# A change to a kernel

A Trainium2 kernel in Tile. Each change is traced through the code before it is run; then its result is given, and at the end why.

## The inputs

From the reference program:

~~~python
D_MODEL = 1024
BATCH = 1
SEQ = 256
DEPTH = 2
GRID_W = 64
CTX_LEN = 256
NORM_EPS = 1e-6
FFN_DIM = 4 * D_MODEL
HEAD_DIM = 64
RWKV_DIM = D_MODEL // 2
RWKV_HEADS = RWKV_DIM // HEAD_DIM
DECAY_LORA = 64
AAA_LORA = 64
GATE_LORA = 128
RWKV_COLS = 3 * RWKV_DIM + DECAY_LORA + AAA_LORA + GATE_LORA
RWKV_GN_EPS = 64e-5
DIFF_V = 2 * HEAD_DIM
DIFF_HEADS = (D_MODEL // 2) // DIFF_V
DIFF_QK = DIFF_HEADS * 2 * HEAD_DIM
DIFF_COLS = 2 * DIFF_QK + DIFF_HEADS * DIFF_V
HYB_IN = RWKV_COLS + DIFF_COLS
MIX_WIDTH = RWKV_DIM + DIFF_HEADS * DIFF_V
Q_BLOCK = 128
ROPE_BASE = 10000.0
ROPE_AXIS = HEAD_DIM // 2
D_INNER = 2 * D_MODEL
SSD_HEAD_DIM = 64
SSD_HEADS = D_INNER // SSD_HEAD_DIM
SSD_GROUPS = 8
SSD_HPG = SSD_HEADS // SSD_GROUPS
D_STATE = 128
CONV_W = 5
CONV_DIM = D_INNER + 2 * SSD_GROUPS * D_STATE
SSD_IN = D_INNER + CONV_DIM + SSD_HEADS
CHUNK = 128
N_EVEN = (DEPTH + 1) // 2
N_ODD = DEPTH // 2
kernel_name = "hybrid_rwkv7_diffattn_ssd_dit"
~~~

The reference program's inputs, by name, type and shape:

~~~text
x: float32 [1, 256, 1024]
c: float32 [1, 1024]
ctx: float32 [1, 256, 1024]
c_ctx: float32 [1024]
ada_w: float32 [2, 1024, 6144]
ada_b: float32 [2, 6144]
norm1_g: float32 [2, 1024]
norm2_g: float32 [2, 1024]
mlp_w1: float32 [2, 1024, 4096]
mlp_w2: float32 [2, 4096, 1024]
hy_w_in: float32 [1, 1024, 3328]
hy_w_out: float32 [1, 1024, 1024]
rwkv_mu: float32 [1, 1792]
rwkv_w0: float32 [1, 2, 512]
rwkv_w_up: float32 [1, 2, 64, 512]
rwkv_a0: float32 [1, 2, 512]
rwkv_a_up: float32 [1, 2, 64, 512]
rwkv_g_up: float32 [1, 128, 512]
rwkv_k_k: float32 [1, 512]
rwkv_k_a: float32 [1, 512]
rwkv_r_k: float32 [1, 8, 64]
rwkv_ln_w: float32 [1, 512]
rwkv_ln_b: float32 [1, 512]
diff_lq1: float32 [1, 64]
diff_lk1: float32 [1, 64]
diff_lq2: float32 [1, 64]
diff_lk2: float32 [1, 64]
diff_subln_g: float32 [1, 128]
ssd_w_in: float32 [1, 1024, 6176]
ssd_conv_w: float32 [1, 5, 4096]
ssd_conv_b: float32 [1, 4096]
ssd_dt_bias: float32 [1, 2, 32]
ssd_a_log: float32 [1, 2, 32]
ssd_d: float32 [1, 32]
ssd_norm_g: float32 [1, 2048]
ssd_w_out: float32 [1, 2048, 1024]
norm_f_g: float32 [1024]
~~~

## The kernel

This version passes the check below. Parts that the changes do not touch are left out, as marked.

~~~python
from contextlib import ExitStack
from itertools import chain, islice
import concourse.bass as bass
import concourse.tile as tile
from concourse import mybir
F32 = mybir.dt.float32
F32R = mybir.dt.float32r
I32 = mybir.dt.int32
AF = mybir.ActivationFunctionType
ALU = mybir.AluOpType
AX = mybir.AxisListType
PSUM = bass.MemoryType.PSUM
DRAM = bass.MemoryType.DRAM
ADD, SUB, MUL, MIN, MAX = ALU.add, ALU.subtract, ALU.mult, ALU.min, ALU.max
D = 1024
T = 256
NT = 512
EPS = 1e-6
GN_EPS = 64e-5
LAM0 = 0.8 - 0.6
NEG_E = -0.6065306597126334
PK = {}
# ... lines 23 to 30 left out
NPK = _o
def _cols(spec):
    d, o = {}, 0
    for n, w in spec:
        d[n] = (o, w)
        o += w
    return d, o
CT, NCT = _cols((("id", 128), ("ones", 128), ("bones", 128), ("mf", 128), ("mb", 128), ("cm", 256)))
CA, NCA = _cols((("perm", 128), ("cos", 256), ("sin", 256)))
CS, NCS = _cols((("trif", 128), ("trib", 128), ("strf", 128), ("strb", 128)))
def build(ctx: ExitStack, tc, xT, cT, pk_d, ct_d, ca_d, cs_d, lora_d, gup_d, cb_d, ada_w, adaT, w_in, w_out, w1, w2,
# ... lines 42 to 44 left out
    def dump(name, ap):
        if dbg is not None and name in dbg:
            nc.sync.dma_start(out=dbg[name], in_=ap)
    const = ctx.enter_context(tc.tile_pool(name="const", bufs=1))
    main = ctx.enter_context(tc.tile_pool(name="main", bufs=1))
    gen = ctx.enter_context(tc.tile_pool(name="gen", bufs=2))
    cm = ExitStack()
    mid = cm.enter_context(tc.tile_pool(name="mid", bufs=1, side="right"))
    dram = ctx.enter_context(tc.tile_pool(name="dram", bufs=1, space=DRAM))
    def ps_pools(stack, *bufs, names=("mm", "g", "ch")):
        for n, b in zip(names, bufs):
            PS[n] = stack.enter_context(tc.tile_pool(name=f"ps_{n}", bufs=b, space=PSUM, reuse_waits="tile"))
    PS = {}
    def mm(o, l, r, start=True, stop=True):
        pe.matmul(o, lhsT=l, rhs=r, start=start, stop=stop)
    def tt(o, a, b, op):
        dve.tensor_tensor(o, a, b, op)
    def ts(o, a, s1, op0, s2=None, op1=None):
        if op1 is None:
            dve.tensor_scalar(o, a, s1, None, op0)
        else:
            dve.tensor_scalar(o, a, s1, s2, op0, op1)
    def stt(o, a, s, b, op0, op1):
        dve.scalar_tensor_tensor(o, a, s, b, op0, op1)
    def actf(o, i, f, scale=1.0, bias=0.0, **kw):
        act.activation(out=o, in_=i, func=f, scale=scale, bias=bias, **kw)
    def psm(shape, name="mm"):
        return PS["mm"].tile(shape, F32, name=name, tag="mm")
    def psg(shape, name="g"):
        return PS["g"].tile(shape, F32, name=name, tag="g")
    def psc(shape, name="ch"):
        return PS["ch"].tile(shape, F32, name=name, tag="ch")
    pk = const.tile([128, NPK], F32, name="pk")
    nc.sync.dma_start(out=pk, in_=pk_d)
    ct = const.tile([128, 256], F32, name="ct")
    nc.sync.dma_start(out=ct, in_=ct_d[:, 0:256])
    def PV(n):
        o, w = PK[n]
        return pk[:, o:o + w]
    ident, ones = ct[:, 0:128], ct[:, 128:256]
    def rsqrt(x, scale, eps, n, tag):
        y, xh, t = (gen.tile([128, n], F32, name="nw_" + k, tag=tag + k) for k in "yxt")
# ... lines 87 to 100 left out
    def w_raw_tile(shape):
        return wpool.tile(shape, F32, name="wraw", tag="raw", bufs=3)
    def w_raw(view, shape, q=nc.sync):
        r = w_raw_tile(shape)
        q.dma_start(out=r, in_=view)
        return r
    def w_split(raw, shape, eng=dve, cp=False):
        h = wpool.tile(shape, F32R, name="wh", tag="wh", bufs=3)
        l = wpool.tile(shape, F32R, name="wl", tag="wl", bufs=3)
        if cp:
            pool.tensor_copy(h, raw)
        else:
            actf(h, raw, AF.Copy)
        eng.tensor_tensor(l, raw, h.bitcast(F32), SUB)
        return h, l
    def kview(w):
        return w.rearrange("(p j) n -> p j n", j=8)
    def fview(w):
        return w.rearrange("(j p) n -> p j n", p=128)
    def w_tiles(view, c0, n, eng=dve, npool=0, ncp=0):
        for b in range(0, n, 128):
            w = min(128, n - b)
            yield w_split(w_raw(view[:, :, c0 + b:c0 + b + w], [128, 8, w]), [128, 8, w],
                          pool if b < 128 * npool else eng, b < 128 * ncp)
    def gemm(ps, wt, rh, rl, n0, n1, k0=0, start=True, stop=True):
        h, l = wt
        for k in range(8):
            st, sp = start and k == 0, stop and k == 7
            mm(ps, h[:, k], rh[:, k0 + k, n0:n1], st, False)
            mm(ps, h[:, k], rl[:, k0 + k, n0:n1], False, False)
            mm(ps, l[:, k], rh[:, k0 + k, n0:n1], False, sp)
    csil = const.tile([128, 8, 32], F32, name="csil")
    cth = const.tile([128, 16], F32, name="cth")
# ... lines 134 to 137 left out
    mods = [const.tile([128, 6, 2, 8], F32, name=f"mods{l}") for l in range(2)]
    def ada(jobs, alloc, w, ahead=3, q=None):
        tiles = [(l, m, j, c) for l, m in jobs for j in range(8) for c in range(0, D, w)]
        raws = []
        n = w // 8
        def load():
            if tiles:
                l, m, j, c = tiles.pop(0)
                r = alloc([128, w], "araw")
                (nc.sync if q is None else q).dma_start(
                    out=r, in_=ada_w.rearrange("(p j) n -> p j n", j=8)[:, j, m * D + c:m * D + c + w])
                raws.append(r)
        for _ in range(ahead):
            load()
        for l, m in jobs:
# ... lines 153 to 161 left out
            row = gen.tile([128, 2, 128], F32, name="adarow", tag="adarow", bufs=1)
# ... lines 163 to 169 left out
    def ada_rows(jobs, p, bufs, ahead, q, W):
        cb = p.tile([128, 2, D], F32, name="cb")
# ... lines 172 to 180 left out
        tiles = [(l * 6 + m - 5, j, c) for l, m, _ in jobs for j in range(8) for c in range(0, D, W)]
        raws = []
        def load():
            if tiles:
                m, j, c = tiles.pop(0)
                raws.append(p.tile([128, W], F32, name="arow", tag="arow", bufs=bufs))
                q.dma_start(out=raws[-1], in_=adaT[m][:, j, c:c + W])
# ... lines 188 to 190 left out
        for l, m, ns in jobs:
            sums = gen.tile([128, 2, 8, n], F32, name="asum", tag="asum", bufs=1)
# ... lines 193 to 203 left out
            b = PK["adab"][0] + 48 * l + m * 8
            tt(o, sums[:, 0:ns, :, 0], pk[:, b:b + 8].unsqueeze(1).to_broadcast([128, ns, 8]), ADD)
    def run(*gs):
        while True:
            for g, n in gs:
                for _ in range(n):
                    if next(g, g) is g and g is gs[0][0]:
                        return
    def norm_acc(p, n):
        return [p.tile([128, T], F32, name=f"acc{n}"), None, 0]
    def norm_add(acc, x):
        a, _, n = acc
        acc[2] += 1
        if n == 0:
            actf(a, x, AF.Square)
        else:
            sq = gen.tile([128, T], F32, name="sq", tag="sq" if n < 7 else "nap", bufs=2)
            actf(sq, x, AF.Square)
            if n < 7:
                tt(a, a, sq, ADD)
            else:
                acc[1] = sq
    def norm_rstd(acc):
        ps = psg([128, 2], "nps")
        for i, a in enumerate(acc[0:2]):
            for q in range(2):
                mm(ps[:, q:q + 1], a[:, q * 128:q * 128 + 128], ones[:, 0:1], i == 0 and q == 0, i == 1 and q == 1)
        r = rsqrt(ps, 1.0 / D, EPS, 2, "nr")
        pb = psg([128, T], "npb")
        for q in range(2):
            mm(pb[:, q * 128:q * 128 + 128], r[:, q:q + 1].to_broadcast([128, 128]), ident)
        return pb
    def norm(x, accs, l, gname, m_sh, m_sc, hh, hl, ss, eng=dve):
        g = PV(gname)[:, l * 8:l * 8 + 8]
        pbs, gs = {}, {}
        for s in ss:
            pbs[s] = norm_rstd(accs[s])
            gs[s] = gen.tile([128, 8], F32, name="gs", tag="gs", bufs=2)
            stt(gs[s], mods[l][:, m_sc, s], 1.0, g, ADD, MUL)
        for j in range(8):
            yield
            for s in ss:
                c = slice(s * T, s * T + T)
                t = gen.tile([128, T], F32, name="nap", tag="nap", bufs=2)
# ... lines 248 to 251 left out
    def halloc():
        hh = main.tile([128, 8, NT], F32R, name="hh", tag="hh")
        hl = main.tile([128, 8, NT], F32R, name="hl", tag="hl")
        return hh, hl
    def residual(ps, x, l, m, j, accs=None, dst=None, ss=None):
        dst = dst or x
        for i, s in enumerate(ss or range(len(x))):
            stt(dst[s][:, j], ps[:, i * T:i * T + T], mods[l][:, m, s, j:j + 1], x[s][:, j], MUL, ADD)
            if accs is not None:
                norm_add(accs[s], dst[s][:, j])
    E2 = [slice(0, 64), slice(64, 128)]
    Q = lambda d, b: slice(64 * d + 32 * b, 64 * d + 32 * b + 32)
    with ExitStack() as c1:
# ... lines 265 to 267 left out
        reg = c1.enter_context(tc.tile_pool(name="reg", bufs=1))
        cr = reg.tile([128, NCT - 256], F32, name="cr")
        def CV(n):
            o, w = CT[n]
            return cr[:, o - 256:o - 256 + w]
        def r4(shape, name):
            return reg.tile(shape, F32, name=name, tag="r4", bufs=6)
        wv = kview(w_in)
        todo, ready = [], []
        def w_unit():
            w_ahead(3)
            return ready.pop(0)
        def w_ahead(n):
            while todo and len(ready) < n:
                v, c, k, eng = todo.pop(0)
                r, h, l = (reg.tile([128, 4, 128], dt, name=nm, tag=nm, bufs=b)
                           for nm, dt, b in (("rw", F32, 3), ("rh", F32R, 3), ("rl", F32R, 3)))
                nc.sync.dma_start(out=r, in_=v[:, k:k + 4, c:c + 128])
                actf(h, r, AF.Copy)
                eng.tensor_tensor(l, r, h.bitcast(F32), SUB)
                ready.append((h, l))
        def unit(ps, ah, al, k0, start, stop, c=slice(0, NT), wt=None):
            h, l = wt or w_unit()
            for k in range(4):
                mm(ps, h[:, k], ah[:, k0 + k, c], start and k == 0, False)
                mm(ps, h[:, k], al[:, k0 + k, c], False, False)
                mm(ps, l[:, k], ah[:, k0 + k, c], False, stop and k == 3)
        def in_half(ps, i):
            unit(ps, hh, hl, 4 * i, i == 0, i == 1)
        def enqueue(v, cols, ks=(0, 4), engs=(pool,)):
            todo.extend((v, c, k, engs[i % len(engs)]) for i, c in enumerate(cols) for k in ks)
        for k in (0, 4):
            enqueue(wv, [1536, 512], (k,), (dve,))
        enqueue(wv, [0, 1024], (0, 4), (dve,))
        for hp in range(1, 4):
            enqueue(wv, [512 + 128 * hp, 128 * hp, 1024 + 128 * hp], (0, 4), (dve,))
        enqueue(wv, [1664], (0, 4), (dve,))
        for hd in range(4):
            enqueue(wv, [1792 + 512 * i + 128 * hd for i in range(3)])
        def split(src, hi, lo):
            actf(hi, src, AF.Copy)
            tt(lo, src, hi.bitcast(F32), SUB)
        with tc.tile_pool(name="x0", bufs=1) as xp:
            x0 = [xp.tile([128, 8, T], F32, name=f"x0{s}") for s in range(2)]
# ... lines 312 to 314 left out
            araw = lambda sh, n: r4(sh, n) if next(i) % 3 else xp.tile(sh, F32, name=n, tag="araw", bufs=3)
# ... lines 316 to 319 left out
            for s in range(2):
# ... lines 321 to 326 left out
                gs[s] = gen.tile([128, 8], F32, name="gs", tag="gs", bufs=2)
                stt(gs[s], mods[0][:, 1, s], 1.0, PV("n1")[:, 0:8], ADD, MUL)
            for j in range(8):
                for s in range(2):
                    c = slice(s * T, s * T + T)
                    t = gen.tile([128, T], F32, name="nap", tag="nap", bufs=2)
# ... lines 333 to 339 left out
        mixd = dram.tile([128, 8, NT], F32, name="mixd")
        bond = [dram.tile([128, 4, T], F32, name=f"bond{i}") for i in range(2)]
        gated = dram.tile([128, 4, NT], F32, name="gated")
        vtd = dram.tile([NT, 512], F32, name="vtd")
        ard = dram.tile([128, 2, 4, 512], F32, name="ard")
        bkd = dram.tile([128, 4, 1024], F32, name="bkd")
        scr = [[dram.tile([128, 1024], F32, name=f"{n}scr{i}") for n in "LZY"] for i in range(2)]
        def ar_tile(p, name):
            return p.tile([128, 2, 4, 4, 2, 64], F32, name="AR", tag=name)
        def bk_tile(p, name):
            return p.tile([128, 4, 4, 4, 64], F32, name="BK", tag=name)
        R1, R0 = dict(AR=ar_tile(mid, "ar"), BK=bk_tile(mid, "bk")), {}
        for i, R in enumerate((R0, R1)):
            R["PC"] = reg.tile([128, 2, 4, 4], F32, name=f"PC{i}")
            R["TT"] = reg.tile([128, 4, 8, 64], F32, name=f"TT{i}")
        def rwkv_T(R, s, eng):
            L_, Z_, Y_ = scr[s]
            TT = R["TT"]
# ... lines 358 to 365 left out
            Z = r4([128, 32, 32], "Z")
            zf = Z.rearrange("p a b -> p (a b)")
            pool.memset(zf, 0.0)
            pool.memset(zf[:, 0:1024:33], 1.0)
            yield
            for q in range(31):
                n, m = 31 - q, q + 1
                tb = reg.tile([128, 256], F32, name="tb", tag="tb", bufs=1)
                t3 = tb[:, 0:n * m].rearrange("p (a b) -> p a b", b=m)
                eng.tensor_tensor(t3, Lp[:, q, q + 1:32].unsqueeze(2).to_broadcast([128, n, m]),
                                  Z[:, q, 0:m].unsqueeze(1).to_broadcast([128, n, m]), MUL)
                eng.tensor_tensor(Z[:, q + 1:32, 0:m], Z[:, q + 1:32, 0:m], t3, SUB)
                yield
# ... lines 379 to 382 left out
            ZX = r4([128, 4, 8, 32], "ZX")
# ... lines 384 to 400 left out
            for c2 in range(2):
# ... lines 402 to 409 left out
                actf(TT[Q(1, 1), c_, :, 0:32], xp_[Q(1, 1)], AF.Copy, scale=-1.0)
                pool.memset(TT[Q(0, 1), c_, :, 0:32], 0.0)
                pool.memset(TT[Q(1, 0), c_, :, 32:64], 0.0)
            yield
        nc.sync.dma_start(out=cr, in_=ct_d[:, 256:NCT])
        ca = reg.tile([128, NCA], F32, name="ca")
        nc.sync.dma_start(out=ca, in_=ca_d)
        with tc.tile_pool(name="prep", bufs=1) as pp:
            def ring(name, shape, bufs):
                return pp.tile(shape, F32, name=name, tag=name, bufs=bufs)
            lora = pp.tile([128, 1024], F32, name="lora")
            nc.sync.dma_start(out=lora, in_=lora_d)
            gup = pp.tile([128, 512], F32, name="gup")
            nc.sync.dma_start(out=gup, in_=gup_d)
            sm = pp.tile([128, 60], F32, name="sm")
# ... lines 425 to 434 left out
            wda = pp.tile([128, NT], F32, name="wda")
            sg = pp.tile([128, NT], F32, name="sg")
            e1s = [pp.tile([128, 2, 4, 66], F32, name=f"e1{i}") for i in range(2)]
            for e in e1s:
                e = e.rearrange("p d c t -> p (d c) t")
                pool.memset(e[:, :, 0:1], 1.0)
                pool.memset(e[:, :, 65:66], 1.0)
            rot = [0]
            def bank():
                rot[0] += 1
                return PS["x"].tile([128, NT], F32, name="inps", tag="x") if rot[0] % 3 == 0 else psm([128, NT], "inps")
            def shiftmix(n, o, ps=None):
                if ps is None:
                    ps = bank()
                    in_half(ps, 0)
                    yield
                    in_half(ps, 1)
                p3 = lambda a: a.rearrange("p (s t) -> p s t", s=2)
                actf(o, ps, AF.Identity, scale=mu1[:, n:n + 1])
                for i, j in ((slice(0, T - 1), slice(1, T)), (slice(1, T), slice(0, T - 1))):
                    stt(p3(o)[:, :, j], p3(ps)[:, :, i], muh[:, n:n + 1], p3(o)[:, :, j], MUL, ADD)
            def kk_norm(hp, k):
# ... lines 457 to 464 left out
                for q in range(4):
                    for e in range(2):
                        mm(kb[E2[e], q * 128:q * 128 + 128], rn[:, 2 * q + e:2 * q + e + 1].to_broadcast([128, 64]),
                           ident)
                kk2 = ring("kk2", [128, NT], 2)
# ... lines 470 to 472 left out
            def v_tok(hp, v):
                vp = psg([128, 4, 128], "vp")
                for q in range(4):
                    pe.transpose(vp[:, q], v[:, q * 128:q * 128 + 128], ident)
                vt = ring("vtk", [128, 4, 128], 2)
                actf(vt, vp, AF.Copy)
                nc.scalar.dma_start(
                    out=vtd.rearrange("(q p) c -> p q c", p=128)[:, :, hp * 128:hp * 128 + 128], in_=vt)
            def stream(hp, s, krv):
                R = (R0, R1)[s]
                cs_ = slice(s * T, s * T + T)
                k_ = krv[0][:, cs_]
                bd = lambda a: a.unsqueeze(1).to_broadcast([128, 2, T])
                cd = lambda a: a.rearrange("p d (c t) -> p d c t", t=64)
                c3 = lambda a: a.rearrange("p (c t) -> p c t", t=64)
                if s == 1:
                    AR, BK = R["AR"][:, :, hp], R["BK"][:, hp]
                else:
                    AR, BK = r4([128, 2, 4, 2, 64], "ARs"), r4([128, 4, 4, 64], "BKs")
# ... lines 492 to 505 left out
                for d in range(2):
                    sl = slice(None, None, 1 - 2 * d)
                    dve.tensor_tensor_scan(cs[:, d, sl], CV("cm"), lw[:, d, sl], 0.0, MUL, ADD)
                e1 = e1s[s]
                actf(e1[:, :, :, 1:65], cd(cs), AF.Exp)
                e2 = cs
                actf(e2, cs, AF.Exp, scale=-1.0)
# ... lines 513 to 521 left out
                for d in range(2):
                    stt(AR[:, d, :, 0], c3(kk2), 2.0, e1[:, d, :, 2 * d:2 * d + 64], MUL, MUL)
                for e in range(2):
                    ps = psc([128, 4, 64], "Lps")
                    for c in range(4):
                        for d in range(2):
                            l, r = BK[E2[e], c, 3 * d], AR[E2[e], d, c, 0]
                            mm(ps[E2[d], c], *((l, r) if d == 0 else (r, l)))
                    actf(R["TT"][:, :, 2 * hp + e], ps, AF.Copy)
                yield
                r_, v_ = krv[1][:, cs_], krv[2][:, cs_]
                pool.tensor_tensor(ka, cd(km_), cd(e2), MUL)
                for d in range(2):
                    pool.tensor_tensor(AR[:, d, :, 1], c3(r_), e1[:, d, :, 1:65], MUL)
                    ce = 1 + 63 * (1 - d)
                    actf(R["PC"][:, d, :, hp], e1[:, d, :, ce], AF.Copy)
                if s == 0:
                    nc.gpsimd.dma_start(out=ard[:, :, hp], in_=AR.rearrange("p d c i t -> p d (c i t)"))
                    nc.gpsimd.dma_start(out=bkd[:, hp], in_=BK.rearrange("p c i t -> p (c i t)"))
                bsum = gen.tile([128, T], F32, name="bsum", tag="sq", bufs=2)
                pool.tensor_tensor(bsum, km_[:, 0], km_[:, 1], ADD)
                stt(bsum, bsum, rkh[:, hp:hp + 1], r_, MUL, MUL)
                bp = psg([128, T], "bp")
                mm(bp, CV("bones"), bsum)
                bo = reg.tile([128, T], F32, name="bo", tag="bo", bufs=2)
                tt(bo, v_, bp, MUL)
                nc.sync.dma_start(out=bond[s][:, hp], in_=bo)
            def gate(hp):
                gp = psg([128, NT], "gt")
                mm(gp, gup[:, hp * 128:hp * 128 + 128], sg)
                gs_ = ring("smq", [128, NT], 2)
                actf(gs_, gp, AF.Copy)
                nc.scalar.dma_start(out=gated[:, hp], in_=gs_)
# ... lines 555 to 578 left out
            krvs, kks, early = [], [], []
            T1, T0 = rwkv_T(R1, 1, dve), rwkv_T(R0, 0, dve)
            after = {}
            step = lambda g, n=1: lambda: [next(g, None) for _ in range(n)]
            for hp in range(4):
                K = (lambda hp: (yield from kk_norm(hp, krvs[hp][0])))(hp)
# ... lines 585 to 593 left out
            A = ada([(0, m) for m in range(2, 5)], lambda sh, n: ring("arow", sh, 3), D, 2)
# ... lines 595 to 605 left out
        at = c1.enter_context(tc.tile_pool(name="at", bufs=1, reuse_waits="tile"))
        S = at.tile([128, 2, 4, 2, 64], F32, name="S")
        pool.memset(S.rearrange("p d h e v -> p (d h e v)"), 0.0)
        def rwkv_pre(R, s, st, G):
            chs = (st, 3 - st)
            G["tok"] = r4([128, 2, 4, 128], "tok")
            UV = G["UV"] = at.tile([128, 2, 8, 64], F32, name="UV", tag="UV", bufs=2)
            for d in range(2):
                c = chs[d]
                bk = lambda q, hp: R["BK"][q, hp, c, 2 * d:2 * d + 2].rearrange("p a t -> p (a t)")
                t0 = s * T + 64 * c
                nc.scalar.dma_start(out=UV[E2[1 - d], d], in_=vtd[t0:t0 + 64].rearrange("t (h v) -> t h v", h=8))
                G[d] = r4([128, 2, 4, 128], "GM")
                m_ = CV(("mf", "mb")[d]).unsqueeze(1).to_broadcast([128, 4, 128])
                gps = [(psc if s else psg)([128, 4, 128], "gp") for _ in range(2)]
                for hp in range(4):
                    for e in range(2):
                        mm(gps[e][:, hp], bk(E2[e], hp), R["AR"][E2[e], d, hp, c].rearrange("p a t -> p (a t)"))
                for e in range(2):
                    tt(G[d][:, e], gps[e], m_, MUL)
                    yield
                tk = (psc if s else psg)([128, 4, 128], "tk")
                for hp in range(4):
                    pe.transpose(tk[:, hp], bk(slice(0, 128), hp), ident)
                actf(G["tok"][:, d], tk, AF.Copy)
                yield
        def rwkv_step(R, st, G, s):
            chs = (st, 3 - st)
            UV = G["UV"]
            first = s == 1 and st == 0
            ar = lambda d, hp, i: R["AR"][:, d, hp, chs[d], i]
            sv = lambda d, hp: S[:, d, hp].rearrange("p e v -> p (e v)")
            rp = psc([128, 8, 64], "rp")
            for h in range(8):
                for d in range(2):
                    q = E2[1 - d]
                    mm(rp[E2[d], h], G[d][q, h % 2, h // 2, 0:64], UV[q, d, h], h == 0, first and h == 7)
            if not first:
                for hp in range(4):
                    for d in range(2):
                        mm(rp[E2[d], 2 * hp:2 * hp + 2].rearrange("p e v -> p (e v)"), ar(d, hp, 0), sv(d, hp),
                           False, hp == 3)
            r_ = at.tile([128, 8, 64], F32, name="r_", tag="r_")
            actf(r_, rp, AF.Copy)
            yp = psc([128, 8, 64], "yp")
            if not first:
                for hp in range(4):
                    for d in range(2):
                        mm(yp[E2[chs[d] // 2], 2 * hp:2 * hp + 2].rearrange("p e v -> p (e v)"), ar(d, hp, 1),
                           sv(d, hp), hp == 0, False)
            yield
            up = psc([128, 8, 64], "up")
            for h in range(8):
                for d in range(2):
                    mm(up[E2[d], h], R["TT"][E2[d], chs[d], h], r_[E2[d], h])
            actf(UV[E2[0], 0], up[E2[0]], AF.Copy, scale=-1.0)
            actf(UV[E2[1], 1], up[E2[1]], AF.Copy, scale=-1.0)
            yield
            if st < 3 or s == 1:
                sp = psc([128, 2, 4, 64], "sp")
                for d in range(2):
                    for h in range(8):
                        e = h % 2
                        mm(sp[E2[e], d, h // 2], G["tok"][:, d, h // 2, 64 * e:64 * e + 64], UV[:, d, h])
                for e in range(2):
                    q = E2[e]
                    Sd = S[q, :, :, e]
                    tt(Sd, sp[q], Sd, ADD)
                    for d in range(2):
                        pc = R["PC"][q, d, chs[d]].unsqueeze(2).to_broadcast([64, 4, 64])
                        tt(Sd[:, d], Sd[:, d], pc, MUL)
            yield
            for h in range(8):
                for d in range(2):
                    mm(yp[E2[chs[d] // 2], h], G[d][:, h % 2, h // 2, 64:128], UV[:, d, h], first and h == 0, h == 7)
            if st < 2:
                actf(R["Y"][:, st], yp, AF.Copy)
            else:
                tt(R["Y"][:, 3 - st], yp, R["Y"][:, 3 - st], ADD)
            yield
        def rwkv_chain():
            G = {}
            yield from rwkv_pre(R1, 1, 0, G)
            for i in range(8):
                R, st, s = (R1, i, 1) if i < 4 else (R0, i - 4, 0)
                if st == 0:
                    R["Y"] = at.tile([128, 2, 8, 64], F32, name="Y", tag=f"Y{s}")
# ... lines 693 to 696 left out
                P = rwkv_pre(R1 if j < 4 else R0, int(j < 4), j % 4, Gn) if j < 8 else iter(())
                for k, _ in enumerate(rwkv_step(R, st, G, s)):
                    for _ in range((2, 2, 1, 1)[k]):
                        next(P, None)
                    yield
                G = Gn
        def load_r0():
            R0["AR"], R0["BK"] = ar_tile(main, "hh"), bk_tile(main, "hl")
            for d in range(2):
                nc.sync.dma_start(out=R0["AR"][:, d].rearrange("p h c i t -> p (h c i t)"),
                                  in_=ard[:, d].rearrange("p h n -> p (h n)"))
                nc.sync.dma_start(out=R0["BK"][:, 2 * d:2 * d + 2].rearrange("p h c i t -> p (h c i t)"),
                                  in_=bkd[:, 2 * d:2 * d + 2].rearrange("p h n -> p (h n)"))
        def rwkv_ln(R, i):
            Y = R["Y"][:, i]
            sm8 = lambda n: gen.tile([128, 8], F32, name=n, tag=n)
            mean, var = sm8("lnm"), sm8("lnv")
            b8 = lambda a: a.unsqueeze(2).to_broadcast([128, 8, 64])
            dve.tensor_reduce(mean, Y, AX.X, ADD)
            ts(mean, mean, -1.0 / 64, MUL)
            tt(Y, Y, b8(mean), ADD)
            sq = at.tile([128, 8, 64], F32, name="lnsq", tag="r_")
            actf(sq, Y, AF.Square)
            dve.tensor_reduce(var, sq, AX.X, ADD)
            yield
            r = rsqrt(var, 1.0 / 64, GN_EPS, 8, "ln")
            tt(Y, Y, b8(r), MUL)
            yield
        def rwkv_out(R, s):
            cs_ = slice(s * T, s * T + T)
            for hp in range(4):
# ... lines 728 to 732 left out
                t1 = reg.tile([128, T], F32, name="ot", tag="ot", bufs=2)
                bo = gen.tile([128, T], F32, name="bo", tag="nap", bufs=2)
                ga_ = gen.tile([128, T], F32, name="ga_", tag="sq", bufs=2)
# ... lines 736 to 746 left out
        pa = ca_.enter_context(tc.tile_pool(name="pa", bufs=1, reuse_waits="tile"))
        def ring(name, shape, bufs):
            return pa.tile(shape, F32, name=name, tag=name, bufs=bufs)
        AV = lambda n: ca[:, CA[n][0]:CA[n][0] + CA[n][1]]
        lam = pa.tile([128, 4], F32, name="lam")
        sub8 = pa.tile([128, 1], F32, name="sub8")
        ts(sub8, PV("sub"), 1.0 - LAM0, MUL)
        pv = PV("lam")
        lp = pa.tile([128, 2, 64], F32, name="lamp")
        for i in range(2):
            tt(lp[:, i], pv[:, i * 128:i * 128 + 64], pv[:, i * 128 + 64:i * 128 + 128], MUL)
        dve.tensor_reduce(lam[:, 0:2], lp, AX.X, ADD)
        actf(lam[:, 0:2], lam[:, 0:2], AF.Exp)
        tt(lam[:, 2:3], lam[:, 1:2], lam[:, 0:1], SUB)
        ts(lam[:, 2:3], lam[:, 2:3], -LAM0, ADD)
        H = {}
        def proj(hd):
            qT, kT, qr, vt = H[hd] = [ring(n, sh, 2) for n, sh in (
                ("qT", [128, NT]), ("kT", [128, NT]), ("qr", [128, T]), ("vt", [128, 4, 128]))]
            def rope(dst, o):
                rp = psg([128, T], "rope")
                mm(rp, AV("perm"), dst[:, 0:T])
                t = gen.tile([128, T], F32, name="rt", tag="nap", bufs=2)
                tt(t, rp, AV("sin"), MUL)
                tt(o, dst[:, 0:T], AV("cos"), MUL)
                tt(o, o, t, ADD)
# ... lines 773 to 790 left out
        def att_a(hd, s, qi):
            qT, kT, qr, vt = H[hd][:4]
            k0 = NT - (NT if s == 0 else T)
            P = []
            scs = [psg([128, NT], "sc") for _ in range(2)]
            if s == 0:
                for m, q in enumerate(E2):
                    mm(scs[m][:, 0:T], qr[q, qi * 128:qi * 128 + 128], kT[q, 0:T])
            for m, q in enumerate(E2):
                mm(scs[m][:, T:NT], qT[q, s * T + qi * 128:s * T + qi * 128 + 128], kT[q, T:NT])
            for m in range(2):
                sc = scs[m]
                st_ = gen.tile([128, 4], F32, name="st_", tag=f"st{m}")
                dve.tensor_reduce(st_[:, 0:1], sc[:, k0:NT], AX.X, MAX)
                ts(st_[:, 1:2], st_[:, 0:1], -0.125, MUL)
                pt = ring(f"pt{m}", [128, NT], 2)
                actf(pt[:, k0:NT], sc[:, k0:NT], AF.Exp, scale=0.125, bias=st_[:, 1:2], accum_out=st_[:, 2:3])
                P.append((pt, st_))
            for pt, st_ in P:
                dve.reciprocal(st_[:, 3:4], st_[:, 2:3])
            (p0, s0), (p1, s1) = P
            tt(s1[:, 3:4], s1[:, 3:4], lam[:, 2:3], MUL)
# ... lines 813 to 815 left out
        def att_b(hd, s, qi, p0):
            wp = psg([128, 4, 128], "awt")
            ks = slice(0 if s == 0 else 2, 4)
            for k in range(4)[ks]:
                pe.transpose(wp[:, k], p0[:, k * 128:k * 128 + 128], ident)
            wt_ = ring("awt", [128, 4, 128], 2)
            actf(wt_[:, ks], wp[:, ks], AF.Copy)
            return wt_
        def att_c(hd, s, qi, wt_):
            vt = H[hd][3]
            if (s, qi) == (1, 0):
                H[hd] += [ring("O", [128, 2, 2, 128], 2), gen.tile([128, 4], F32, name="ssq", tag="ssq")]
            O, ssq = H[hd][4:]
            op = psg([128, 128], "aop")
            k0 = 0 if s == 0 else 2
            for k in range(k0, 4):
                mm(op, wt_[:, k], vt[:, k], k == k0, k == 3)
            actf(O[:, s, qi], op, AF.Copy)
            junk = reg.tile([128, 128], F32, name="junk", tag="junk")
            actf(junk, O[:, s, qi], AF.Square, accum_out=ssq[:, 2 * s + qi:2 * s + qi + 1])
        def att_d(hd):
            O, ssq = H[hd][4:]
            r = rsqrt(ssq, 1.0 / 128, EPS, 4, "an")
            for s in range(2):
                for qi in range(2):
                    i = 2 * s + qi
                    ts(O[:, s, qi], O[:, s, qi], r[:, i:i + 1], MUL)
        def att_e(hd):
            O = H[hd][4]
            op = psg([128, NT], "aot")
            for i in range(4):
                pe.transpose(op[:, i * 128:i * 128 + 128], O[:, i // 2, i % 2], ident)
            t1 = ring("at1", [128, NT], 1)
            ts(t1, op, sub8, MUL)
            nc.sync.dma_start(out=mixd[:, 4 + hd], in_=t1)
        def attention():
# ... lines 852 to 854 left out
            P = iter(())
            for i in range(len(us) + 3):
                if i < len(us) and i % 4 == 0:
                    for c in P:
                        yield c
                    P = proj(i // 4 + 1) if i < 12 else iter(())
# ... lines 861 to 873 left out
        def merge(main_, fill, share):
            b = 0.0
            for _ in main_:
                b += share
                while b > 0:
                    c = next(fill, None)
                    if c is None:
                        break
                    b -= c
        def mix_in(ks):
            for k in ks:
                c = slice(T if k < 4 else 0, NT)
                ma = aw.tile([128, NT], F32, name="ma", tag="ma", bufs=2)
                nc.sync.dma_start(out=ma[:, c], in_=mixd[:, k, c])
                split(ma[:, c], mh[:, k, c], ml[:, k, c])
                yield 0
        kept = {}
        def out_proj(k0, js, ss=(0, 1)):
            n = T * len(ss)
            for j in js:
                ps = psm([128, n], "wo")
                wt = kept.pop(j, None) or w_unit()
                if ss == (1,) and j > 4:
                    kept[j] = wt
                unit(ps, mh, ml, k0, True, True, slice(ss[0] * T, ss[0] * T + n), wt)
                residual(ps, X, 0, 2, j, nrm if k0 == 0 else None, None, ss)
                if ss == (0,):
                    w_ahead(len(ready) + 1)
                yield 2.6 * len(ss) / 2
        F = attention()
        C = rwkv_chain()
# ... lines 905 to 920 left out
        mh = mid.tile([128, 8, NT], F32R, name="mh", tag="ar")
        ml = mid.tile([128, 8, NT], F32R, name="ml", tag="bk")
        xm = cm.enter_context(tc.tile_pool(name="xm", bufs=1, side="right", reuse_waits="tile"))
        X = [xm.tile([128, 8, T], F32, name=f"x{s}") for s in range(2)]
# ... lines 925 to 927 left out
        aw = c1.enter_context(tc.tile_pool(name="aw", bufs=1, reuse_waits="tile"))
        wov = fview(w_out)
        def w_out_tiles():
            for j in range(0, 8, 2):
                enqueue(wov, (128 * j, 128 * j + 128), (4,))
                enqueue(wov, (128 * j, 128 * j + 128), (0,))
            yield from mix_in(range(4, 8))
            yield from out_proj(4, (0, 1))
            yield from mix_in(range(4))
            yield from out_proj(0, (0, 1), (1,))
            for j in range(2, 8, 2):
                yield from out_proj(4, (j, j + 1))
                yield from out_proj(0, (j, j + 1), (1,))
        W = w_out_tiles()
        with ExitStack():
# ... lines 943 to 949 left out
            run((W, 1))
            enqueue(wov, range(0, 640, 128), (0,), ((dve, pool), (pool,))[1])
            hh, hl = halloc()
            hh, hl = halloc()
            n2 = lambda s: norm(X, nrm, 0, "n2", 3, 4, hh, hl, (s,), (dve, pool)[0 >> s & 1])
            N1, N0 = n2(1), n2(0)
            run((out_proj(0, (5, 6, 7, 0, 1, 2, 3, 4), (0,)), 1), (N1, 1))
# ... lines 957 to 964 left out
    wpool = ctx.enter_context(tc.tile_pool(name="w", bufs=2, reuse_waits="tile"))
    def gemm_first(pss, wts, rh, rl, n, lat_norm=None):
        m = n % NT or T
        def prods(ps, wt, k, c, start, stop):
            if len(wt) == 1:
                if k % 2:
                    for i, b in enumerate((rh, rl)):
                        for j in (k - 1, k):
                            mm(ps[32 * (j % 4):32 * (j % 4) + 32, c], wt[0][:, j], b[:, j, c].bitcast(F32),
                               start and i == 0, stop and i == 1)
                return
            for i, (a, b) in enumerate(((0, rh), (0, rl), (1, rh))):
                mm(ps[:, c], wt[a][:, k], b[:, k, c], start and i == 0, stop and i == 2)
        if lat_norm:
            next(lat_norm)
            for ps, wt in zip(pss, wts):
                for k in range(8):
                    prods(ps, wt, k, slice(T, n), k < (1, 4)[len(wt) == 1], False)
            run((lat_norm, 1))
        for k in range(8):
            for ps, wt in zip(pss, wts):
                prods(ps, wt, k, slice(0, m), not lat_norm and k == 0, k >= (7, 4)[len(wt) == 1])
    def mlp(l, x, pool_, hh, hl, accs, lat_norm=None, rstd=None, dst=None, fill=None, next_norm=None):
# ... lines 988 to 991 left out
        def m1(c, n=0):
            if c > 3:
                return
            if c not in hid:
                p, th, tl = (pool_, f"hid_h{c % 2}", f"hid_l{c % 2}") if c % 2 or l else (mid, "ar", "bk")
                hid[c] = [p.tile([128, 8, nt], F32R, name="hid", tag=t) for t in (th, tl)]
                up[c] = enumerate(w_tiles(wv1, c * 1024, 1024, npool=0 if c else 1, ncp=0 if c or l else 0))
# ... lines 999 to 1004 left out
            for ps, (i, _) in zip(pss, its):
                r = pool_.tile([128, nt], F32, name="relu", tag="relu", bufs=3)
                if rstd is None:
                    actf(r, ps, AF.Relu)
                else:
                    sh = gen.tile([128, 1], F32, name="sh", tag="sh", bufs=3)
# ... lines 1011 to 1013 left out
                h, q = hid[c][0][:, i], pool_.tile([128, nt], F32, name="sqr", tag="sqr", bufs=2)
# ... lines 1015 to 1054 left out
    late = ctx.enter_context(tc.tile_pool(name="late", bufs=1, reuse_waits="tile"))
    xl = late.tile([128, 8, T], F32, name="xl")
    cx = ExitStack()
    xcp = cx.enter_context(tc.tile_pool(name="xcp", bufs=1, reuse_waits="tile"))
    xc = xcp.tile([128, 8, T], F32, name="xc")
    nrm = [norm_acc(xcp, s) for s in range(2)]
    with tc.tile_pool(name="mlp0", bufs=1, reuse_waits="tile") as mp:
        AD = ada_rows([(0, 5, 2), (1, 0, 2), (1, 1, 2)] + [(1, m, 1) for m in range(2, 6)], mp, 2, 2, (nc.sync, nc.gpsimd, nc.scalar)[0], 512)
        h2 = []
        def next_norm(s):
            if s:
                h2[:] = halloc()
            yield from norm([xl, xc], nrm, 1, "n1", 0, 1, *h2, (s,), (dve, pool)[0 >> s & 1])
# ... lines 1068 to 1070 left out
    X = [xl, xc]
    dump("x2", xl)
    hh, hl = h2
    ORDER = "abeababeab"
    sv = kview(s_in)
    ov = [fview(s_out[i * 1024:i * 1024 + 1024]) for i in range(2)]
    E = lambda i: (dve, pool)[i]
# ... lines 1078 to 1084 left out
    def w_next():
        while specs and len(split_) < 1 + 1:
            split_.extend(w_tiles(*specs.pop(0)))
        return split_.pop(0)
# ... lines 1089 to 1092 left out
    with ExitStack() as c1:
        sp = c1.enter_context(tc.tile_pool(name="ssd", bufs=1, reuse_waits="tile"))
        cst = sp.tile([128, NCS], F32, name="cst")
        nc.sync.dma_start(out=cst, in_=cs_d)
        SV = lambda n: cst[:, CS[n][0]:CS[n][0] + CS[n][1]]
        yg = sp.tile([128, 16, T], F32, name="yg")
        dts = sp.tile([128, 4, 64], F32, name="dts")
        om = sp.tile([128, 2, 64], F32, name="om")
        cst_tok = sp.tile([128, 2, 64], F32, name="cst_tok")
        csd = dram.tile([64, T], F32, name="csd")
        cwh = sp.tile([128, 160], F32, name="cwh")
        cbh = sp.tile([128, 32], F32, name="cbh")
        ts(cwh, PV("cw"), 0.5, MUL)
        ts(cbh, PV("cb"), 0.5, MUL)
        def t1k(shape, name, **kw):
            return sp.tile(shape, F32, name=name, tag="t1k", bufs=4)
        def t2k(shape, name, **kw):
            return sp.tile(shape, F32, name=name, tag="t2k", bufs=4)
        ps = done.pop(0)
        sel = sp.tile([128, 32], F32, name="sel")
# ... lines 1113 to 1122 left out
        actf(e, e, AF.Exp, scale=-1.0)
# ... lines 1124 to 1134 left out
        av = sp.tile([128, 64], F32, name="av")
# ... lines 1136 to 1154 left out
        omL, eT = (sp.tile([128, 64], F32, name=n) for n in ("omL", "eT"))
# ... lines 1156 to 1168 left out
        def conv(ps, t, o, ns):
            p3 = lambda a: a.rearrange("p (s t) -> p s t", s=ns)
            a = t2k([128, ns * T], "cva")
            w = lambda k: cwh[:, 5 * t + k:5 * t + k + 1]
            actf(a, ps, AF.Identity, scale=w(2), bias=cbh[:, t:t + 1])
            for d in (-2, -1, 1, 2):
                i, j = slice(max(d, 0), T + min(d, 0)), slice(max(-d, 0), T - max(d, 0))
                stt(p3(a)[:, :, j], p3(ps)[:, :, i], w(d + 2), p3(a)[:, :, j], MUL, ADD)
            th = t2k([128, ns * T], "cvt")
            actf(th, a, AF.Tanh)
            stt(o, th, 1.0, a, ADD, MUL)
        def stage_a(g):
            BT = sp.tile([128, NT], F32, name="BT", tag="BT", bufs=2)
            CT_ = sp.tile([128, T], F32, name="CT_", tag="CT_", bufs=2)
            xs = sp.tile([128, 2, NT], F32, name="xs", tag="xs", bufs=2)
            sz = sp.tile([128, 2, T], F32, name="sz", tag="sz", bufs=2)
# ... lines 1185 to 1211 left out
        def decays(g):
            cs = sp.tile([128, 2, 4, T], F32, name="csb", tag="csb", bufs=1)
            nc.sync.dma_start(
                out=cs, in_=csd.rearrange("(d h) t -> d h t", d=2)[:, 4 * g:4 * g + 4].partition_broadcast(128))
            eL = sp.tile([128, 2, 2, T], F32, name="eL", tag="eL", bufs=2)
# ... lines 1217 to 1220 left out
            Rs = [sp.tile([128, 2, 4, 128], F32, name="R", tag="R", bufs=4) for _ in range(2)]
# ... lines 1222 to 1233 left out
        def stage_b(g):
# ... lines 1235 to 1242 left out
            CB = sp.tile([128, 2, 2, 128], F32, name="CB", tag="CB", bufs=1)
            for d in range(2):
                tt(CB[:, d], cb, SV(("trif", "trib")[d]).unsqueeze(1).to_broadcast([128, 2, 128]), MUL)
            xd = sp.tile([128, 2, 2, 256], F32, name="xd", tag="xd", bufs=1)
            xo = sp.tile([128, 2, 2, 256], F32, name="xo", tag="xo", bufs=1)
            xw = sp.tile([128, 2, 256], F32, name="xw", tag="xw", bufs=1)
# ... lines 1249 to 1269 left out
            H = sp.tile([128, 2, 2, 256], F32, name="H", tag="H", bufs=2)
# ... lines 1271 to 1324 left out
        for g in range(8):
            A, B = stage_a(g + 1) if g < 7 else iter(()), stage_b(g)
            E_ = decays(g + 1) if g < 7 else iter(())
# ... lines 1328 to 1333 left out
            if g == 6:
                yh = main.tile([128, 16, T], F32R, name="yh", tag="hh")
                yl = main.tile([128, 16, T], F32R, name="yl", tag="hl")
# ... lines 1337 to 1343 left out
    X = [xl]
    accs = [norm_acc(late, i) for i in range(2)]
    with tc.tile_pool(name="mlp1", bufs=1, reuse_waits="tile") as mp:
        hh, hl = (mp.tile([128, 8, T + 2], F32R, name=n, tag=n) for n in ("uh", "ul"))
        rstd = mp.tile([128, T], F32, name="rstd")
        gs = mp.tile([128, 8], F32, name="gs1")
# ... lines 1350 to 1363 left out
    ot = main.tile([128, 8, T], F32, name="ot", tag="hl")
# ... lines 1365 to 1369 left out
    pbs = main.tile([128, T], F32, name="pbs", tag="hh")
# ... lines 1371 to 1378 left out
def _np_consts():
# ... lines 1380 to 1382 left out
    def put(n, a):
        for spec, c in tabs:
            if n in spec:
                o, w = spec[n]
                c[:a.shape[0], o:o + w] = a
    p = np.arange(128)[:, None]
    put("id", np.eye(128, dtype=f))
    put("id64", np.tile(np.eye(64, dtype=f), (2, 1)))
# ... lines 1391 to 1418 left out
    put("cm", np.tile((np.arange(256) % 64 != 0).astype(f)[None], (128, 1)))
# ... lines 1420 to 1425 left out
def _layout(inp):
# ... lines 1427 to 1430 left out
    def put(n, a):
        o, w = PK[n]
        pk[:, o:o + w] = a
    pj = lambda v: v.reshape(-1, 128, 8).transpose(1, 0, 2).reshape(128, -1)
    jp = lambda v: v.reshape(-1, 128).T
    rep = lambda v: np.tile(v.reshape(1, -1), (128, 1))
# ... lines 1437 to 1457 left out
    def cols(w):
        r, n = w.shape
        return np.ascontiguousarray(w.reshape(r, 128, 8).transpose(0, 2, 1)).reshape(r, n)
# ... lines 1461 to 1464 left out
    arrs = dict(
        xT=tr(g["x"][0]), cT=tr(g["ctx"][0]), pk=pk, ct=ct, ca=ca, cs=cs, lora=lora, gup=g["rwkv_g_up"][0],
        cb=np.tile(np.concatenate([g["c"].reshape(-1), g["c_ctx"].reshape(-1)]), (128, 1)),
# ... lines 1468 to 1471 left out
def kernel(**inputs):
# ... lines 1473 to 1477 left out
    for name, a in _layout(inputs).items():
        arrays[f"in_{name}_dram"] = a
        args.append(nc.dram_tensor(f"in_{name}_dram", a.shape, mybir.dt.from_np(a.dtype), kind="ExternalInput").ap())
    args.append(nc.dram_tensor("out_0_dram", (128, 8, T), F32, kind="ExternalOutput").ap())
# ... lines 1482 to 1488 left out
~~~

## The check

Each version is built for the chip and then run in the instruction-level simulator with its race detector on. The run must end, and the outputs must be finite and agree with the reference within bounds. A version can fail by a data race, a semaphore race, a deadlock, NaN or inf, wrong values, a read of memory that it has not written, or a refusal by the build. The simulator fills memory that was never written with NaN and refuses most reads of bytes that still belong to an earlier tile. Tile gives a tile its slot at its first write; tiles of one tag take their slots in the order in which the code first writes them, while other ready work may be reordered; a deadlock over slots is found when the kernel is built. The race detector takes semaphore waits and drains, with what follows from them, as order. Queue order serves between TensorE's matmuls and transposes, except in the row-tile case below; on another engine it does not order a compute instruction's write after an earlier compute instruction's read, whatever the distance. It also counts as data races, when nothing orders them, two engines on one PSUM bank and 32-partition quadrant, reads included; two matmuls from different row tiles of one tiling mode into one bank and quadrant; and two Pool instructions in which different Q7 cores both read or both write the same 16 partitions, the cores being counted from each operand's start partition. A wait on an engine's compute instruction covers its earlier compute instructions. Most reads of SBUF or PSUM bytes last written under another tensor's name are refused, padding included.

## Change 1, to the kernel above

~~~diff
--- before.py
+++ after.py
@@ -534,7 +534,7 @@
                 for d in range(2):
                     pool.tensor_tensor(AR[:, d, :, 1], c3(r_), e1[:, d, :, 1:65], MUL)
                     ce = 1 + 63 * (1 - d)
-                    actf(R["PC"][:, d, :, hp], e1[:, d, :, ce], AF.Copy)
+                    actf(R["PC"][:, d, ::1 - 2 * d, hp], e1[:, d, :, ce], AF.Copy)
                 if s == 0:
                     nc.gpsimd.dma_start(out=ard[:, :, hp], in_=AR.rearrange("p d c i t -> p d (c i t)"))
                     nc.gpsimd.dma_start(out=bkd[:, hp], in_=BK.rearrange("p c i t -> p (c i t)"))
@@ -606,6 +606,8 @@
         at = c1.enter_context(tc.tile_pool(name="at", bufs=1, reuse_waits="tile"))
         S = at.tile([128, 2, 4, 2, 64], F32, name="S")
         pool.memset(S.rearrange("p d h e v -> p (d h e v)"), 0.0)
+        SC = at.tile([128, 2, 4, 64], F32, name="SC")
+        pool.memset(SC.rearrange("p d h v -> p (d h v)"), 0.0)
         def rwkv_pre(R, s, st, G):
             chs = (st, 3 - st)
             G["tok"] = r4([128, 2, 4, 128], "tok")
@@ -667,13 +669,10 @@
                     for h in range(8):
                         e = h % 2
                         mm(sp[E2[e], d, h // 2], G["tok"][:, d, h // 2, 64 * e:64 * e + 64], UV[:, d, h])
-                for e in range(2):
-                    q = E2[e]
-                    Sd = S[q, :, :, e]
-                    tt(Sd, sp[q], Sd, ADD)
-                    for d in range(2):
-                        pc = R["PC"][q, d, chs[d]].unsqueeze(2).to_broadcast([64, 4, 64])
-                        tt(Sd[:, d], Sd[:, d], pc, MUL)
+                tt(SC, sp, SC, ADD)
+                tt(SC, SC, R["PC"][:, :, st].unsqueeze(3).to_broadcast([128, 2, 4, 64]), MUL)
+                actf(S[E2[0], :, :, 0], SC[E2[0]], AF.Copy)
+                dve.tensor_copy(S[E2[1], :, :, 1], SC[E2[1]])
             yield
             for h in range(8):
                 for d in range(2):
~~~

### Trace

1. The hunks.
- Hunk 1: the ScalarE copy into `R["PC"]` ([128, 2, 4, 4], pool `reg`) gets chunk index `::1 - 2 * d`, which is step +1 for d=0 and step -1 for d=1.
- Hunk 2: a new tile `SC` [128, 2, 4, 64] fp32 in pool `at`, default tag, zeroed by a Pool memset after the memset of `S`.
- Hunk 3: six VectorE ops on `S` are removed. In their place come two VectorE ops on `SC` over 128 partitions (reading PSUM tile `sp`, tag "ch", and `PC[:, :, st]`), a ScalarE copy `SC[0:64]` to `S[0:64, :, :, 0]`, and a VectorE copy `SC[64:128]` to `S[64:128, :, :, 1]`.

2. Hunk 1, index mapping. Does the reader find the same decay?
- Old write: `PC[:, d, c, hp] = e1[:, d, c, ce]`. Old read: `PC[q, d, chs[d]]` with `chs = (st, 3 - st)`.
- New write, d=0: `::1`, unchanged. New write, d=1: `::-1` walks slots 3, 2, 1, 0 while the source walks c = 0..3, so slot k holds chunk 3-k.
- New read `PC[:, :, st]`: st=0 gives d0 chunk 0 and d1 chunk 3; st=1 gives 1 and 2; st=2 gives 2 and 1; st=3 gives 3 and 0. These equal `chs` on every trip.
- `ce` is 64 for d=0 and 1 for d=1, untouched.
- All four slots are written for each d and each hp 0..3, for R0 and R1, so the tile is fully written under its own name.

3. Hunk 1, legality. For d=1, hp=0 the offsets are 28, 24, 20, 16; for hp=3 they are 31, 27, 23, 19. All lie inside the 32 elements per partition, and dim 0 still steps one row. The start is fp32-aligned. A negative step already builds on VectorE (`sl = slice(None, None, 1 - 2 * d)` in the scan). The Trainium skill, in "SBUF — State Buffer", describes a compute-engine operand as a start address with step and count pairs, later dims being element steps inside the partition, and records a backward step measured on VectorE reads. For a negative-step ScalarE output the Trainium skill does not say. This stays a small build risk, with no printed rule broken.

4. Other readers of `PC`. The only printed reader is the one in hunk 3. Lines of `stream` and `rwkv_chain` are left out. Among printed lines the layout change has one writer and one reader, and they agree.

5. Hunk 2. `SC` costs 2·4·64·4 = 2048 bytes per partition. The SBUF total cannot be formed from the printed lines, so no sum is made. `SC` has its own tag with `bufs=1` and one tile, so no other tile waits on its slot. Its first write is the memset, an SBUF target, which is legal on Pool, and it precedes the first read `tt(SC, sp, SC, ADD)`.
- Neighbour on Pool: the memset of `S`. Do different Q7 cores write the same 16 partitions? Both operands start at partition 0 and span 128, so core k writes partitions 16k..16k+15 in both instructions. The mapping is identical, so the detector's condition of different cores is not met.

6. Hunk 3, meaning of the state. Old code: `Sd = S[q, :, :, e]` with `q = E2[e]`, shape [64, 2, 4, 64]. It updates `S[0:64, :, :, 0]` and `S[64:128, :, :, 1]` only. The off-diagonal blocks stay at the memset's zero. `sp[E2[e], d, h // 2]` is written for d 0..1 and h 0..7, which covers both partition halves × 2 × 4 × 64 columns, so all of `sp` (512 fp32, one bank) is written before the 128-partition read. `SC[p]` therefore stands for the diagonal block of partition p.
- Recurrence, old: Sd ← (sp + Sd) · pc. New: SC ← (sp + SC) · pc, then copied to the diagonal.
- i=0 (s=1, st=0): SC = (sp + 0) · PC1[:, :, 0]; `S` was 0 as well. Same values.
- i=3 (s=1, st=3): `st < 3 or s == 1` holds, the update uses slot 3.
- i=4 (s=0, st=0): R0's PC, state carried over in `SC` as it was in `S`.
- i=7 (s=0, st=3): the block is skipped, as before.
Lines 693 to 696 of `rwkv_chain` are left out; no printed line writes `S` other than the memset and this block, so on the printed code `SC` and the diagonal of `S` remain equal.

7. Shapes and operands.
- `PC[:, :, st]` is [128, 2, 4] (d, hp); `unsqueeze(3)` gives [128, 2, 4, 1], broadcast to [128, 2, 4, 64]. The hp axis lines up with `h // 2` of `sp`. Steps are 16, 1, 0: three free dims.
- `tt(SC, sp, SC, ADD)`: one PSUM input, one SBUF input, within the one-PSUM-input rule.
- `tt(SC, SC, PC...)`: both SBUF inputs start at partition 0, so it is no split-quadrant instruction. The output overlaps its input exactly, and `tensor_tensor` has no two-port mode.
- The ScalarE copy runs 0:64 to 0:64, the VectorE copy 64:128 to 64:128. Shapes are [64, 2, 4, 64] on both sides; the destination steps are 512, 128, 1. Source and destination of the copy are different tiles, so the two-port overlap warning does not apply.

8. Ordering. The removed block carried these waits: VectorE on the `sp` matmuls, VectorE writes of `S` after the TensorE reads `sv(d, hp)` in `rp` and `yp`, and next step's matmuls after those writes. The new instructions touch the same tracked tiles, and Tile derives RAW, WAR and WAW waits from tile accesses.
- Add after the `sp` matmuls: RAW on `sp`. Multiply after add: RAW on `SC`.
- Both copies: RAW on `SC`, WAR against this step's `sv` matmuls.
- Next step's add writes `SC` after the ScalarE copy read it: WAR on `SC`, also implied through copy → `rp` matmuls → `r_` → `up` → `UV` → `sp`.
- The two copies write disjoint partitions of `S` and read disjoint partitions of `SC`, all in SBUF.
- PSUM: `sp` has a single reader now, on VectorE; ScalarE reads `SC`, not the bank, so no second engine joins that bank.

9. Deadlock. No ring tag gains a tile; `sp` is released after one read instead of two. The added ScalarE copy depends only on instructions traced earlier, between the `UV` copies and the `Y` copy, so it adds no cycle.

10. Weighing. No fault follows from the printed lines: the values match trip by trip, every new read has an earlier writer, and the orderings are tile dependencies. Open risks, in order of meeting: 2 KiB more SBUF at build, the negative-step ScalarE output at build, an unprinted access to `S` or `PC`. The riskiest new access is `R["PC"][:, :, st]` for d=1, closed by the `::1 - 2 * d` write. The version is expected to pass.

Verdict before the run: it passes the check (chance of passing: 82 in 100).

### Result

The version passed the check. It also gave the right result on a Trainium2 chip.

## Why change 1 passed

A near version failed with a data race:

~~~text
PsumBankConflict: PSUM bank conflict (core 0): PE WRITE(rp_3197) and the earlier PE WRITE(rp_3197) both use PSUM bank 7, partitions 0-31, and nothing orders them: the earlier instruction is PE instruction #1349 and engine PE is only synchronized with PE instructions through #1330. PSUM collision: two Tensor Engine matmuls from different row tiles (stationary operands at SBUF partitions 64 and 0, tiling mode 64x64) write the same PSUM bank quadrant (partitions 0-63 and 0-63) without ordering. The PE array runs different row tiles of one tiling mode concurrently; on trn2 this is NRT error 1004 (PSUM_COLLISION) at 4 or more fp32 columns per matmul and silently wrong sums at 1-2 columns.
[cut]
~~~

From that version to this one:

~~~diff
--- before.py
+++ after.py
@@ -605,6 +605,8 @@
         ps_pools(c1, 3, 3, names=("g", "ch"))
         at = c1.enter_context(tc.tile_pool(name="at", bufs=1, reuse_waits="tile"))
-        S = at.tile([128, 2, 4, 64], F32, name="S")
-        pool.memset(S.rearrange("p d h v -> p (d h v)"), 0.0)
+        S = at.tile([128, 2, 4, 2, 64], F32, name="S")
+        pool.memset(S.rearrange("p d h e v -> p (d h e v)"), 0.0)
+        SC = at.tile([128, 2, 4, 64], F32, name="SC")
+        pool.memset(SC.rearrange("p d h v -> p (d h v)"), 0.0)
         def rwkv_pre(R, s, st, G):
             chs = (st, 3 - st)
@@ -634,6 +636,6 @@
             UV = G["UV"]
             first = s == 1 and st == 0
-            ar = lambda d, h, i: R["AR"][E2[h % 2], d, h // 2, chs[d], i]
-            sv = lambda d, h: S[E2[h % 2], d, h // 2]
+            ar = lambda d, hp, i: R["AR"][:, d, hp, chs[d], i]
+            sv = lambda d, hp: S[:, d, hp].rearrange("p e v -> p (e v)")
             rp = psc([128, 8, 64], "rp")
             for h in range(8):
@@ -642,14 +644,16 @@
                     mm(rp[E2[d], h], G[d][q, h % 2, h // 2, 0:64], UV[q, d, h], h == 0, first and h == 7)
             if not first:
-                for h in range(8):
+                for hp in range(4):
                     for d in range(2):
-                        mm(rp[E2[d], h], ar(d, h, 0), sv(d, h), False, h == 7)
+                        mm(rp[E2[d], 2 * hp:2 * hp + 2].rearrange("p e v -> p (e v)"), ar(d, hp, 0), sv(d, hp),
+                           False, hp == 3)
             r_ = at.tile([128, 8, 64], F32, name="r_", tag="r_")
             actf(r_, rp, AF.Copy)
             yp = psc([128, 8, 64], "yp")
             if not first:
-                for h in range(8):
+                for hp in range(4):
                     for d in range(2):
-                        mm(yp[E2[chs[d] // 2], h], ar(d, h, 1), sv(d, h), h == 0, False)
+                        mm(yp[E2[chs[d] // 2], 2 * hp:2 * hp + 2].rearrange("p e v -> p (e v)"), ar(d, hp, 1),
+                           sv(d, hp), hp == 0, False)
             yield
             up = psc([128, 8, 64], "up")
@@ -666,6 +670,8 @@
                         e = h % 2
                         mm(sp[E2[e], d, h // 2], G["tok"][:, d, h // 2, 64 * e:64 * e + 64], UV[:, d, h])
-                tt(S, sp, S, ADD)
-                tt(S, S, R["PC"][:, :, st].unsqueeze(3).to_broadcast([128, 2, 4, 64]), MUL)
+                tt(SC, sp, SC, ADD)
+                tt(SC, SC, R["PC"][:, :, st].unsqueeze(3).to_broadcast([128, 2, 4, 64]), MUL)
+                actf(S[E2[0], :, :, 0], SC[E2[0]], AF.Copy)
+                dve.tensor_copy(S[E2[1], :, :, 1], SC[E2[1]])
             yield
             for h in range(8):
~~~

The easiest place to break was the layout of `S`. The change runs the update on a compact `SC`, but keeps `S` as [128, 2, 4, 2, 64] with zero off-diagonal blocks, its diagonal blocks refilled by `actf(S[E2[0], :, :, 0], SC[E2[0]], AF.Copy)` and the `dve.tensor_copy`. So `ar(d, hp, 0)` and `sv(d, hp)` still span all 128 partitions, one row tile.

The near version read the compact state directly: `R["AR"][E2[h % 2], ...]` against `S[E2[h % 2], d, h // 2]`. For one `d`, even and odd `h` take stationary operands at partitions 0 and 64 and both write `rp[E2[d], h]`, one bank. The message names PE writes to `rp_3197` from row tiles at partitions 64 and 0, both onto partitions 0-63. The pair is likely two d=0 state matmuls, or one of them and a `G[d][q, ...]` matmul, whose q starts at 64 for d=0.

The rule: different row tiles of one tiling mode may not write one bank and quadrant unordered. It comes from the message; the Trainium skill, "PSUM — Partial Sum Buffer", agrees. The `G` matmuls also stand in the passing kernel, protected from each other by `q = E2[1 - d]`: one row tile per output half. The 128-row state matmuls that share `rp` with them are not of the 64x64 tiling mode. The reversed `PC` write matches `chs = (st, 3 - st)`. The version was also right on the chip.

The trace in hindsight. The forecast was right. Steps 2 and 6 decided it: the `::1 - 2 * d` write matches `chs` on every trip, and `SC` equals the diagonal of `S`. Steps 4 and 6 rested on left-out lines of `stream` and `rwkv_chain` not touching `PC` or `S`; step 5 formed no SBUF total. The build and the chip run settle those, and the negative-step ScalarE output of step 3. Step 6 noted the zero off-diagonal blocks but did not name what the wide `S` protects: the state matmuls into `rp` and `yp` stay one 128-row tile.

To carry over. When a change compacts or relays out a tile that matmuls read, check whether the operands' start partition now varies between matmuls that write the same PSUM bank and quadrant. When it reorders an index at the writer, run the reader's index for every trip.
